# A change to a kernel

A Trainium2 kernel in Tile. Each change is traced through the code before it is run; then its result is given, and at the end why.

## The inputs

From the reference program:

~~~python
D_MODEL = 1024
BATCH = 1
SEQ = 1024
DEPTH = 2
N_MIXERS = 2
N_A = (DEPTH + 1) // 2
N_B = DEPTH // 2
N_META = 16
EXPAND = 2
E_CONV = EXPAND * D_MODEL
CONV_WIDTH = 3
E_MLSTM = EXPAND * D_MODEL
N_HEADS = 4
DV = E_MLSTM // N_HEADS
DK = DV // 2
QK = N_HEADS * DK
CHUNK = 64
RMS_EPS = 1e-6
kernel_name = "hybrid_shortconv_mlstm_interleaved"
_drawn_inputs = setup_inputs
def setup_inputs(seed: int = 0) -> dict:
    key = jax.random.key(seed)
    ks = jax.random.split(key, 12)
    f32 = jnp.float32
    x = jax.random.normal(ks[0], (BATCH, SEQ, D_MODEL), f32)
    meta_tokens = jax.random.normal(ks[1], (N_META, D_MODEL), f32)
    norm_w = 1.0 + 0.05 * jax.random.normal(ks[2], (DEPTH, D_MODEL), f32)
    conv_in_w = jax.random.normal(ks[3], (N_A, D_MODEL, 4 * E_CONV), f32) * D_MODEL ** -0.5
    conv_w = jax.random.normal(ks[4], (N_A, CONV_WIDTH, E_CONV), f32) * CONV_WIDTH ** -0.5
    conv_out_w = jax.random.normal(ks[5], (N_A, E_CONV, D_MODEL), f32) * E_CONV ** -0.5
    n_in = 2 * QK + 3 * E_MLSTM + 2 * N_HEADS
    mlstm_in_w = jax.random.normal(ks[6], (N_B, D_MODEL, n_in), f32) * D_MODEL ** -0.5
    i_bias = 0.1 * jax.random.normal(ks[7], (N_B, N_HEADS), f32)
    f_bias = jnp.linspace(3.0, 6.0, N_HEADS, dtype=f32)[None, :] + 0.1 * jax.random.normal(ks[8], (N_B, N_HEADS), f32)
    mlstm_gate_b = jnp.concatenate([i_bias, f_bias], axis=-1)
    mlstm_head_norm_w = 1.0 + 0.05 * jax.random.normal(ks[9], (N_B, E_MLSTM), f32)
    mlstm_out_w = jax.random.normal(ks[10], (N_B, E_MLSTM, D_MODEL), f32) * E_MLSTM ** -0.5
    final_norm_w = 1.0 + 0.05 * jax.random.normal(ks[11], (D_MODEL,), f32)
    return {"x": x, "meta_tokens": meta_tokens, "norm_w": norm_w, "conv_in_w": conv_in_w,
            "conv_w": conv_w, "conv_out_w": conv_out_w, "mlstm_in_w": mlstm_in_w,
            "mlstm_gate_b": mlstm_gate_b, "mlstm_head_norm_w": mlstm_head_norm_w,
            "mlstm_out_w": mlstm_out_w, "final_norm_w": final_norm_w}
def setup_inputs(seed=0):
    import zlib
    import numpy as np
    out = dict(_drawn_inputs(seed))
    spreads = {}
    factors = {'mlstm_head_norm_w': 4.128}
    for name, (base, spread) in spreads.items():
        noise = np.random.default_rng([zlib.crc32(name.encode()), seed]).standard_normal(out[name].shape)
        drawn = base * np.exp(spread * noise) if base else spread * noise
        out[name] = __import__('jax').numpy.asarray(drawn.astype(out[name].dtype))
    for name, factor in factors.items():
        out[name] = (out[name] * factor).astype(out[name].dtype)
    return out
~~~

## The kernel

This version passes the check below. Parts that the changes do not touch are left out, as marked.

~~~python
from contextlib import ExitStack
from copy import copy
from functools import partial
import concourse.bass as bass
import concourse.tile as tile
from concourse import bass_isa, mybir
from concourse._compat import with_exitstack
F32 = mybir.dt.float32
F16 = mybir.dt.float16
I32 = mybir.dt.int32
AF = mybir.ActivationFunctionType
ALU = mybir.AluOpType
AX = mybir.AxisListType
PSUM = bass.MemoryType.PSUM
DRAM = bass.MemoryType.DRAM
P = 128
# ... lines 17 to 42 left out
def trunk(ctx, tc, hx, wci, wco, wqk, wv, woz, wg, wmo, cw, nw, gb, hnw, fnw, out):
    nc = tc.nc
    const = ctx.enter_context(tc.tile_pool(name="const", bufs=1))
    small = ctx.enter_context(tc.tile_pool(name="small", bufs=4))
    wraw = ctx.enter_context(tc.tile_pool(name="wraw", bufs=3))
    wsum = ctx.enter_context(tc.tile_pool(name="wsum", bufs=2))
    whl = ctx.enter_context(tc.tile_pool(name="whl", bufs=5))
    big = ctx.enter_context(tc.tile_pool(name="big", bufs=1))
    bounce = ctx.enter_context(tc.tile_pool(name="bounce", bufs=4, space=DRAM))
    spreading = {}
    class Largest:
        def __init__(self, mx, name, k=1):
# ... lines 55 to 59 left out
            for i in range(k):
                if "psum" in spreading:
                    t = spreading["psum"](f"all_{name}_{i}")[:, :P]
                    nc.tensor.matmul(t, mx[:, i : i + 1].broadcast_to([P, P]), ident, start=True, stop=True)
                else:
                    row = bounce.tile([1, P], F32, tag="row", name=f"row_{name}_{i}")
                    nc.sync.dma_start(row.rearrange("o (p n) -> (o p) n", n=1), mx[:, i : i + 1])
                    t = spreading["pool"].tile([P, P], F32, tag="all", name=f"all_{name}_{i}")
# ... lines 68 to 80 left out
    def block_scale(mx, t, name):
        e = exponent(mx, name)
        s = small.tile([P, 1], F32, tag="s", name=f"s_{name}", bufs=8)
        inv = small.tile([P, 1], F32, tag="inv", name=f"inv_{name}", bufs=8)
# ... lines 85 to 87 left out
    def times(a, b, name, tag="ds"):
        t = small.tile([P, 1], F32, tag=tag, name=name, bufs=8)
# ... lines 90 to 93 left out
    def split(dst, raw, s, eng=None, only=("hi", "lo")):
# ... lines 95 to 105 left out
    class Unit:
# ... lines 107 to 109 left out
        def put(self, raw, names, tag, only=("hi", "lo")):
# ... lines 111 to 120 left out
                r = self.raws[i] if self.raws else wraw.tile([P, 2, 512], F32, tag="raw", name=f"r{i}_{self.name}")
# ... lines 122 to 133 left out
        def largest_in(self, *quarters):
            if self.mx is None:
                self.mx = small.tile([P, 4], F32, tag="mx4", name=f"mx_{self.name}", bufs=1)
# ... lines 137 to 188 left out
            raw = wraw.tile([P, 2, 512], F32, tag="raw", name=f"raw_{self.name}")[:, 0, :]
# ... lines 190 to 321 left out
    with tc.tile_pool(name="rise", bufs=1, space=PSUM) as p:
# ... lines 323 to 331 left out
    kept_pool = ctx.enter_context(tc.tile_pool(name="keep", bufs=1, side="right", reuse_waits="tile"))
    l0 = ExitStack()
    spreading["pool"] = l0.enter_context(tc.tile_pool(name="largest", bufs=3, side="right", reuse_waits="tile"))
# ... lines 335 to 368 left out
                row = self.r[:n, b : b + 1].broadcast_to([n, P])
                ends = [b * n] + [x for x in (512,) if b * n < x < (b + 1) * n] + [(b + 1) * n]
                for lo, hi in zip(ends, ends[1:]):
                    mm(self.acc[:, lo:hi], row, ident[:n, lo - b * n : hi - b * n], lo // 512 not in self.banks, hi in (512, run.stop * n))
                    self.banks.add(lo // 512)
            return self.acc[:, run.start * n : run.stop * n]
        def beside(self, acc):
            other = copy(self)
            other.acc, other.banks = acc, set()
            return other
        def back(self, rs=None):
            at = self.spread()
            rs = self.tmp.tile([P, self.n * self.blocks], F32, name=f"rs_{self.name}") if rs is None else rs
            nc.scalar.copy(rs, at)
            return rs
    class Normed:
        def __init__(self, pool, i, cols, name, spare=None):
            self.i, self.cols = i, cols
            n = cols[0].stop - cols[0].start
            self.rooms = tiles = [pool.tile([P, 2, 2, 2, n], F32, name=f"u32_{name}_{r}") for r in range(2)]
            self.quarters = [[t[:, kh, :, nh, :] for kh in range(2) for nh in range(2)] for t in tiles]
            self.spare = spare or [pool.tile([P, 2, n], F32, name=f"spare_{name}_{r}") for r in range(2)]
        def tiles(self, x, gs):
            for r in gs:
                for k in range(2):
                    kt = 4 * (x // 2) + 2 * r + k
                    yield self.quarters[r][x][:, k], h[:, kt, self.cols[x % 2]], nws[self.i][:, kt : kt + 1]
        def gain(self, x, gs=(0, 1)):
            for q, hv, w in self.tiles(x, gs):
                nc.scalar.activation(q, hv, AF.Identity, scale=w)
        def scale(self, x, rs, gs=(0, 1), eng=None):
            for q, hv, w in self.tiles(x, gs):
                if eng:
                    eng.tensor_tensor(out=q, in0=q, in1=rs, op=ALU.mult)
                else:
                    nc.vector.scalar_tensor_tensor(out=q, in0=hv, scalar=w, in1=rs, op0=ALU.mult, op1=ALU.mult)
    class Squares:
        def __init__(self, pool, w, name):
            self.pool, self.w, self.name = pool, w, name
            self.room = pool.tile([P, 2, 2, w], F32, name=f"ssq_{name}")
            self.sums, self.terms = [None, None], [[], []]
            self.quarters, self.squares = [], []
        def square(self):
            nh, hv = self.quarters.pop(0)
            if self.sums[nh] is not None:
                sq = self.pool.tile([P, 2, self.w], F32, tag="sq", name=f"sq_{self.name}", bufs=3)
                self.squares.append((nh, sq))
            else:
                self.sums[nh] = sq = self.room[:, nh]
                self.terms[nh].append(sq)
            nc.scalar.activation(sq, hv, AF.Square)
        def add(self, eng):
            nh, sq = self.squares.pop(0)
            o = self.sums[nh]
            eng.tensor_tensor(out=o, in0=o, in1=sq, op=ALU.add)
        def total(self, rstd, nh):
            blocks = rstd.blocks // 2
            terms = self.terms[nh] + [sq for n, sq in self.squares if n == nh]
            self.terms[nh], self.squares = [], [x for x in self.squares if x[0] != nh]
            return [partial(rstd.add, t[:, m, b * rstd.n : (b + 1) * rstd.n], (nh * blocks + b,), False) for t in terms for m in range(2) for b in range(blocks)]
    def pool(stack, name, **kw):
        return stack.enter_context(tc.tile_pool(name=name, reuse_waits="tile", **{"bufs": 1, **kw}))
    cw_sb = const.tile([P, NJ, 3], F32, name="cw_sb")
    nc.sync.dma_start(cw_sb, cw)
    gb_sb = const.tile([64, 1], F32, name="gb_sb")
    nc.sync.dma_start(gb_sb, gb)
    hnw_sb = const.tile([P, NJ], F32, name="hnw_sb")
    nc.sync.dma_start(hnw_sb, hnw)
    fnw_sb = const.tile([P, KT], F32, name="fnw_sb")
    nc.sync.dma_start(fnw_sb, fnw)
    ps0, ahead = ExitStack(), ExitStack()
    with l0:
        psum = pool(ps0, "ps0", bufs=4, space=PSUM)
        cpp = pool(l0, "cp0", bufs=4, side="right")
        t0 = ExitStack()
        ub_b = pool(t0, "ub0b")
        QW = TH // 2
        def v2(t):
            return t.rearrange("p (c n) -> p c n", c=2)
        def acc_tile(name):
# ... lines 449 to 454 stand in the diff
            return acc[:, :, :QW]
        uo0 = [[tuple(p.tile([P, 2, TH], F16, name=f"u0_{r}_{x}_{i}") for x in ("hi", "lo")) for i in range(len(OPS))] for r, p in enumerate((kept_pool, ub_b))]
        cols = [slice(0, TH), slice(TH, TOK)]
        row = pool(t0, "row0")
        cx = row.tile([P, 2 + TOK], F32, name="cx")
        nc.vector.memset(cx[:, 0:2], 0.0)
        cxr = cx[:, 2:].rearrange("p (a n) -> p a n", a=2)
        def row_tile(tag, name):
            return row.tile([P, 2, TH], F32, tag=tag, name=name)
        def copy_out(acc, ds, tag, name):
            t = cpp.tile([P, 528], F32, tag="cp", name=f"{tag}_{name}")[:, :TH]
            nc.scalar.activation(v2(t), used(acc), AF.Identity, scale=ds)
            return t
        with ExitStack() as n0:
            nt = pool(n0, "nt0")
            b12 = tuple(nt.tile([P, 4, TH], F16, name=f"b12_{x}") for x in ("hi", "lo"))
            u32 = Normed(nt, 0, cols, "a")
            u = Operands(
                [
                    (q, {"B12": pair(b12, slice(None), slice(2 * r, 2 * r + 2)), **dict(zip(OPS, uo0[r]))})
                    for r, q in enumerate(u32.quarters)
                ],
                u32.spare,
            )
            rstds = [Rstd(nt, flat(acc_tile(f"psn{nh}")), TH // 5, 5, f"a{nh}") for nh in range(2)]
            held = [u32.quarters[kt % 2][kt // 4 * 2 + 1][:, kt // 2 % 2] for kt in range(KT)]
            def squares(nh, kts):
                for kt in kts:
                    nc.scalar.activation(held[kt], h[:, kt, cols[nh]], AF.Square)
            def plus(a, b, eng=None):
                (eng or nc.vector).tensor_tensor(out=held[b], in0=held[a], in1=held[b], op=ALU.add)
            def total(nh, kts):
                for kt in kts:
                    rstds[nh].add(held[kt], range(5), kt == KT - 1)
            def product(name, *terms):
                acc = acc_tile(f"{name}_xc0")
                for n, (a, b) in enumerate(terms):
                    feed(
                        spans(acc), lambda kt: pair(unit.ops[a], slice(None), slice(kt * P, (kt + 1) * P)),
                        lambda kt, c: pair(u.dst[kt // 2][b], slice(None), kt % 2, c), 4, n == 0,
                    )
                return acc
            with by_hand(mybir.EngineType.PE):
                for kt in range(0, KT, 2):
                    squares(0, (kt, kt + 1))
                    plus(kt, kt + 1)
                    if kt == 2:
                        plus(1, 3)
                    if kt > 0:
                        total(0, (kt + 1,))
                step()
                for kt in range(KT):
                    nc.sync.dma_start(h[:, kt, TH:], hx[:, kt, TH:])
                rstds[0].root()
                squares(1, range(4))
                step()
                plus(0, 1, nc.gpsimd)
                rs0 = rstds[0].back()
                u32.scale(0, rs0, (0,))
                squares(1, (4, 5))
                step()
                plus(2, 3, nc.gpsimd)
                total(1, (1, 3))
                plus(4, 5, nc.gpsimd)
                u32.gain(2, (1,))
                squares(1, (6, 7))
                u32.scale(0, rs0, (1,))
                plus(6, 7)
                u32.scale(2, rs0, (1,), nc.gpsimd)
                total(1, (5, 7))
                step()
                u.hi("P1", 0)
                rstds[1].root()
                u.lo("P1", 0)
                u.hi("P2", 2, (1,))
                rs1 = rstds[1].back()
            with by_hand():
                u.lo("P2", 2, (1,), nc.gpsimd)
                u32.scale(2, rs0, (0,))
                u.hi("P2", 2, (0,))
                u.lo("P2", 2, (0,))
                step()
                unit = take("xc0")
                xt = row_tile("xz", "x_0")
                c11 = product("c11", ("P1", "P1"), ("P2", "P2"))
                c21 = product("c21", ("A21", "P1"), ("P4", "P2"))
                u32.gain(3)
                u32.scale(3, rs1, eng=nc.gpsimd)
                u32.scale(1, rs1)
                u.hi("B12", 1)
                u.lo("B12", 1)
                u.hi("P3", 3)
                u.lo("P3", 3)
                c22 = product("c22", ("A21", "B12"), ("P4", "P3"))
                c12 = product("c12", ("P1", "B12"), ("P2", "P3"))
                nc.scalar.activation(v2(xt[:, 0]), used(c11), AF.Identity, scale=unit.ds)
                step()
                u.t1()
                nc.vector.scalar_tensor_tensor(out=v2(cxr[:, 0]), in0=used(c21), scalar=unit.ds, in1=v2(xt[:, 0]), op0=ALU.mult, op1=ALU.mult)
                u.t2()
                u.t3(nc.gpsimd)
                step()
                u.hi("P6", 4)
                u.lo("P6", 4)
                step()
                u.hi("P5", 0)
                u.lo("P5", 0)
                c2 = copy_out(c22, unit.ds, "c2", "xc0")
                nc.scalar.activation(v2(xt[:, 1]), used(c12), AF.Identity, scale=unit.ds)
                nc.gpsimd.tensor_tensor(out=cxr[:, 1], in0=c2, in1=xt[:, 1], op=ALU.mult)
                u.t4(nc.gpsimd)
                u.hi("P7", 1)
                u.lo("P7", 1)
                step()
# ... lines 569 to 574 stand in the diff
            unit = take(name)
            ops = unit.ops
            ds = unit.ds
            step()
            step()
            def run(x, acc, fresh):
                i = OPS.index(x)
                feed(spans(acc), lambda kt: pair(ops[x], slice(None), slice(kt * P, (kt + 1) * P)), lambda kt, c: pair(uo0[kt // 2][i], slice(None), kt % 2, c), 4, fresh)
            x = acc_tile(f"x_{name}")
            w = acc_tile(f"w_{name}")
            run("P1", x, True)
            p1 = copy_out(x, ds, "p1", name)
            run("P2", w, True)
            on11(w, ds, p1)
            step()
            run("P6", x, False)
            u2 = copy_out(x, ds, "u2", name)
            run("P5", w, True)
            p5 = copy_out(w, ds, "p5", name)
            step()
            run("P7", x, False)
            u3 = copy_out(x, ds, "u3", name)
            nc.gpsimd.tensor_tensor(out=u3, in0=u3, in1=p5, op=ALU.add)
            on22(u3)
            run("P3", w, False)
            on12(w, ds, u2)
            step()
            run("P4", x, False)
            on21(x, ds)
        def axpy(dst, acc, ds, addend):
            nc.vector.scalar_tensor_tensor(out=v2(dst), in0=used(acc), scalar=ds, in1=v2(addend), op0=ALU.mult, op1=ALU.add)
        def conv_tile(j, g, between):
            if j > 0:
                xt = row_tile("xz", f"x_{j}")
                c2 = []
                project(
                    f"xc{j}",
                    lambda acc, ds, p: axpy(xt[:, 0], acc, ds, p),
                    lambda acc, ds, p: (
                        axpy(xt[:, 1], acc, ds, p),
                        nc.gpsimd.tensor_tensor(out=cxr[:, 1], in0=c2[0], in1=xt[:, 1], op=ALU.mult),
                    ),
                    lambda acc, ds: nc.vector.scalar_tensor_tensor(out=v2(cxr[:, 0]), in0=used(acc), scalar=ds, in1=v2(xt[:, 0]), op0=ALU.mult, op1=ALU.mult),
                    lambda t: c2.append(t),
                )
            between()
            if j == NJ - 1:
                for un in range(2):
                    units[f"co3_{un}"].largest()
            yh = row_tile("y", f"y_{j}")
            y = yh.rearrange("p a n -> p (a n)")
            nc.scalar.activation(y, cx[:, 2:], AF.Identity, scale=cw_sb[:, j, 2:3])
            for k in (1, 2):
                nc.vector.scalar_tensor_tensor(out=y, in0=cx[:, 2 - k : 2 - k + TOK], scalar=cw_sb[:, j, 2 - k : 3 - k], in1=y, op0=ALU.mult, op1=ALU.add)
            zt = row_tile("xz", f"z_{j}")
            b2 = []
            def gate(i, acc, ds, p):
                axpy(zt[:, i], acc, ds, p)
                nc.scalar.activation(zt[:, i], zt[:, i], AF.Silu)
                nc.gpsimd.tensor_tensor(out=yh[:, i], in0=yh[:, i], in1=zt[:, i], op=ALU.mult)
                if i == 1:
                    nc.gpsimd.tensor_tensor(out=g[:, 1], in0=b2[0], in1=yh[:, 1], op=ALU.mult)
            project(
                f"zb{j}",
                lambda acc, ds, p: gate(0, acc, ds, p),
                lambda acc, ds, p: gate(1, acc, ds, p),
                lambda acc, ds: nc.vector.scalar_tensor_tensor(out=v2(g[:, 0]), in0=used(acc), scalar=ds, in1=v2(yh[:, 0]), op0=ALU.mult, op1=ALU.mult),
                lambda t: b2.append(t),
            )
        class Lane:
            def __init__(self, ops, new, pieces, quarter):
                self.ops, self.new, self.pieces, self.quarter = ops, new, pieces, quarter
        def add_product(name, groups, inv_g, copies, hook=None, direct_in=None, order=None):
            by_products = isinstance(inv_g, dict)
            taken = {}
            for un, gi in order or [(un, gi) for un in range(2) for gi in range(len(groups))]:
                lanes = groups[gi]
                if un not in taken:
                    unit = units.pop(f"{name}_{un}") if by_products else take(f"{name}_{un}")
                    taken[un] = unit.ops, None if by_products else times(unit.inv, inv_g, f"ds_{name}_{un}")
# ... lines 655 to 691 left out
                run("P1", lanes, x, True)
                via_copy(lanes, x, 0, 0, "p1")
                done("P1")
                run("P2", lanes, w, True)
                direct(lanes, w, 0, 0)
                done("P2", (0, 0))
                run("P6", lanes, x, False)
                via_copy(lanes, x, 0, 1, "u2")
                done("P6")
                if len(lanes) == 1 and not order:
                    w = tiles("v")
                run("P5", lanes, w, True)
                direct(lanes, w, 1, 1)
                done("P5")
                run("P7", lanes, x, False)
                via_copy(lanes, x, 1, 1, "u3")
                done("P7", (1, 1))
                run("P3", lanes, w, False)
                direct(lanes, w, 0, 1)
                done("P3", (0, 1))
                run("P4", lanes, x, False)
                direct(lanes, x, 1, 0)
                done("P4", (1, 0))
        def whole_lane(ops, m):
            return Lane(
                ops, lambda name: used(acc_tile(name)),
                lambda acc: [[(acc[:, c], m, slice(c * QW, (c + 1) * QW), True) for c in range(2)]],
                lambda un, mh, nh: v2(h[:, mh * 4 + un * 2 + m, cols[nh]]),
            )
        def part_lane(ops, split):
            n = split[0].stop - split[0].start
            return Lane(
                ops, lambda name: acc_tile(name)[:, :, :n],
                lambda acc: [[(acc[:, m], m, slice(None), True)] for m in range(2)],
                lambda un, mh, nh: h[:, mh * 4 + un * 2 : mh * 4 + un * 2 + 2, split[nh]],
            )
        def copy_two(acc, ds, name):
            n = acc.shape[2]
            t = cpp.tile([P, 528], F32, tag="cp", name=name)[:, : 2 * n].rearrange("p (a n) -> p a n", a=2)
            nc.scalar.activation(t, acc, AF.Identity, scale=ds)
            return t
        def ops_in(t):
            return {x: pair(t, slice(None), i) for i, x in enumerate(OPS)}
        part_ops = [{x: pair(uo0[0][i], slice(None), slice(None), c) for i, x in enumerate(OPS)} for c in (slice(0, 264), slice(264, 520))]
        def conv_out(G, inv_g):
            add_product(f"co{G}", [[whole_lane(ops_in(gt), m) for m in range(2)]], inv_g, copy_two)
        def group_ops(G, g32, mxg):
            s, inv = block_scale(mxg, WT, f"g{G}")
            if G == 3:
                flat = g32.rearrange("p e a n -> p e (a n)")
                for cs, ops in zip(SPLIT0, part_ops):
                    moving_ops([([flat[:, 2 * kh : 2 * kh + 2, c] for kh in range(2) for c in cs], ops)], s, nc.gpsimd)
            else:
                moving_ops([([g32[:, 2 * kh : 2 * kh + 2, i, :] for kh in range(2) for i in range(2)], ops_in(gt))], s)
            return inv
        pending = None
        invs = {}
        def between():
            if pending is not None:
                invs[pending[0]] = group_ops(*pending)
        for j in range(NJ):
            jj = j % 4
            if jj == 0:
                g_new = tmp.tile([P, 4, 2, TH], F32, tag="g32", name=f"g32_{j}")
                m_new = small.tile([P, 4], F32, tag="mxg", name=f"mxg_{j}", bufs=2)
            if j == NJ - 1:
                early = pool(ahead, "ahead", side="right")
                for un in range(2):
                    unit = units[f"co3_{un}"]
                    unit.raws = [early.tile([P, 2, 512], F32, name=f"early_{un}_{i}") for i in range(2)]
                    unit.load()
            conv_tile(j, g_new[:, jj], between)
            absmax(m_new[:, jj : jj + 1], g_new[:, jj].rearrange("p a n -> p (a n)"))
            if pending is not None:
                G = pending[0]
                pending = None
                if G < 2:
                    conv_out(G, invs[G])
            if jj == 3:
                pending = (j // 4, g_new, m_new)
# ... lines 772 to 777 stand in the diff
        uo = tuple(ub.tile([P, 7, 4, HALF], F16, name=f"u1_{x}") for x in ("hi", "lo"))
        um = ub.tile([P, KT, 48], F16, name="um")
        nc.gpsimd.memset(um, 0.0)
        u_ops = {x: pair(uo, slice(None), i) for i, x in enumerate(OPS)}
        meta = slice(0, NMETA)
        halves = [slice(NMETA, NMETA + HALF), slice(NMETA + HALF, TOK)]
        free = [t for ops in uo0[0] for t in ops]
        def kept_tile(dtype=F16, n=TOK):
            t = free.pop().rearrange("p a n -> p (a n)")
            return (t.bitcast(F32) if dtype == F32 else t)[:, :n]
        kt_ = tuple([kept_tile() for _ in range(2)] for _ in range(2))
        qt = tuple([kept_tile(n=SEQ) for _ in range(2)] for _ in range(2))
        qd = {c: kept_tile(F32, 2 * CHUNK).rearrange("p (a n) -> p a n", a=2) for c in range(1, NC)}
        spots = [kept_tile(F32, TOK // 2) for _ in range(3)]
        w_tiles = [t[:, :HALF] for t in spots]
        def kept_at(which, mh, nh):
            t, off = {"k": (kt_, NMETA), "q": (qt, 0)}[which]
            return tuple(x[mh][:, off + nh * HALF : off + (nh + 1) * HALF] for x in t)
        qkv = const.tile([P, 1], F32, name="qkv")
        nc.vector.memset(qkv, QKV_SCALE)
        def keep(dst, t, eng=None):
            nc.scalar.copy(dst[0], t)
            (eng or nc.gpsimd).tensor_tensor(out=dst[1], in0=t, in1=dst[0], op=ALU.subtract)
        def keep_acc(dst, acc):
            nc.scalar.activation(dst[0], acc, AF.Copy, scale=QKV_SCALE)
            nc.vector.scalar_tensor_tensor(out=dst[1], in0=acc, scalar=QKV_SCALE, in1=dst[0], op0=ALU.mult, op1=ALU.subtract)
        def plain(ops, mh, kt, sl=slice(0, P)):
            x = (("P1", "P2"), ("A21", "P4"))[mh][kt // 4]
            o = (kt % 4) * P
            return pair(ops[x], slice(None), slice(o + sl.start, o + sl.stop))
        def meta_products(ops, pm, opened=False):
            for mh in range(2):
                for kt in range(KT):
                    w = plain(ops, mh, kt)
                    first, last = mh == 0 and kt == 0, mh == 1 and kt == KT - 1
                    mm(pm[:, mh * 48 : (mh + 1) * 48], w[0], um[:, kt, :], first and not opened, False)
                    mm(pm[:, mh * 48 : mh * 48 + NMETA], w[1], um[:, kt, 0:NMETA], False, last)
        def meta_keys(pm, name):
            pm = pm.rearrange("p (m n) -> p m n", m=2)
            k32 = small.tile([P, 2, NMETA], F32, tag="k32", name=name, bufs=2)
            nc.scalar.activation(k32, pm[:, :, 32:48], AF.Identity, scale=qkv)
            nc.vector.scalar_tensor_tensor(out=k32, in0=pm[:, :, 0:NMETA], scalar=qkv, in1=k32, op0=ALU.mult, op1=ALU.add)
            for mh in range(2):
                keep(tuple(x[mh][:, :NMETA] for x in kt_), k32[:, mh])
        dram = l1.enter_context(tc.tile_pool(name="dram1", bufs=1, space=DRAM))
        e_d = dram.tile([NH, TOK], F32, name="e_d")
        m_d = dram.tile([NH, TOK], F32, name="m_d")
        i_d = dram.tile([NH, TOK], F32, name="i_d")
        blocks = [(NMETA + b * P, P) for b in range(8)] + [(0, NMETA)]
        acol, wcol, decay = (
            spots[2][:, start : start + a * n].rearrange("p (a n) -> p a n", a=a)
            for start, a, n in ((CHUNK + P, 9, NH), (CHUNK + P + 9 * NH, 9, NH), (CHUNK + P + 18 * NH, NH, NC - 2))
        )
        def decays(hd, room):
            dec = room[:, : SEQ - CHUNK].rearrange("p (c n) -> p c n", c=NC - 1)
            nc.sync.dma_start(room[:, : SEQ - CHUNK], i_d[hd : hd + 1, NMETA + CHUNK :].partition_broadcast(P))
            return dec
        def room(x):
            t = uo[0][:, OPS.index(x)]
            return t[:, 0:2], t[:, 2:4]
        units["co3_1"].rooms = {"a": room("P7"), "b": room("P4"), "c": room("P3"), "d": room("P6")}
        ds3 = {}
        for un in range(2):
            unit = units[f"co3_{un}"]
            if un == 0:
                ready("co3_0")
            else:
                unit.scales()
                for i in range(4):
                    unit.sum(i)
                unit.operands("a")
                unit.operands("d")
            ds = times(unit.inv, invs[3], f"ds_co3_{un}")
            for part in range(2):
                ds3[un, part] = ds
        ahead.close()
        g_unit = take("g")
        dsg = times(g_unit.inv, inv_u[1], "dsg")
        nt = pool(l0, "nt1", side="right")
        sqs = [Squares(nt, 264 - 8 * part, f"b{part}") for part in range(2)]
# ... lines 858 to 867 left out
        rstds, rs, at = [None, None], [None, None], [None, None]
# ... lines 869 to 872 left out
        def totals(part, nh, then=None, behind=0):
            if rstds[part] is None:
                rstds[part] = Rstd(nt, flat(acc_tile(f"psm{part}")), (88, 128)[part], (6, 4)[part], f"b{part}")
# ... lines 876 to 932 left out
        with by_hand(mybir.EngineType.PE):
# ... lines 934 to 937 left out
            acc = {x: acc_tile(f"{x}0") for x in "qk"}
            pg = acc_tile("pg")
# ... lines 940 to 1017 left out
            sq_rooms = [nt.tile([P, 2, 264], F32, tag="sq", name=f"d_{i}", bufs=3).rearrange("p a n -> p (a n)").bitcast(F16) for i in range(3)]
# ... lines 1019 to 1024 left out
            v_unit.largest()
            rows = [t.rearrange("p a b c n -> p (a b c n)") for t in u32.rooms]
            left = [t[:, 3 * TOK :] for t in rows]
            rows = [t[:, i * TOK : (i + 1) * TOK] for t in rows for i in range(3)]
            gate, real = sqs[0].room.rearrange("p a b n -> p (a b n)")[: 32 + NH, :TOK], slice(NMETA, TOK)
            m, e_row, logf, b, i_row = (rows[i][:NH] for i in (0, 1, 3, 4, 5))
            ga = rows[3][32 : 32 + NH]
            zero, ne = rs[1][:NH, : CHUNK + NMETA], left[0][:NH, :NC]
            for cols, src in ((real, pg.rearrange("p c n -> p (c n)")), (meta, pgm)):
                nc.scalar.activation(gate[:, cols], src[: 32 + NH], AF.Identity, scale=dsg[: 32 + NH], bias=gb_sb[: 32 + NH])
                nc.vector.scalar_tensor_tensor(out=gate[:, cols], in0=src[64 : 96 + NH], scalar=dsg[: 32 + NH], in1=gate[:, cols], op0=ALU.mult, op1=ALU.add)
            logi, gf = gate[:NH], gate[32 : 32 + NH]
            u.hi("P4", 2)
            u.lo("P4", 2, eng=pool_)
            nc.scalar.activation(ga, gf, AF.Abs)
            run("q", "P3", 1)
            km = rstds[1].acc[:, 512 + 128 : 512 + 128 + 96]
            meta_products(k_unit.ops, km, True)
            nc.scalar.activation(ga, ga, AF.Exp, scale=-1.0)
            table(AF.Ln)
            nc.vector.memset(zero, 0.0)
            v_unit.scales()
            v_unit.sum(0)
            v_unit.sum(1)
            run("k", "P6", 0)
            copy_acc("k", 0, of["k", 0, 1])
            nc.scalar.activation(ga, ga, AF.Ln, bias=1.0)
            table(AF.Exp)
            axpy("k", 1, of["k", 0, 1])
            nc.vector.scalar_tensor_tensor(out=logf, in0=gf, scalar=0.0, in1=ga, op0=ALU.min, op1=ALU.subtract)
            nc.vector.tensor_tensor_scan(out=m, data0=logf, data1=logi, initial=0.0, op0=ALU.add, op1=ALU.max)
            nc.sync.dma_start(m_d, m)
            run("q", "P6", 0)
            copy_acc("q", 0, of["q", 0, 1])
            axpy("q", 1, of["q", 0, 1])
            seg = [slice(0 if c == 0 else NMETA + c * CHUNK, NMETA + (c + 1) * CHUNK) for c in range(NC)]
            for s in seg:
                nc.vector.tensor_tensor_scan(out=b[:, s], data0=logf[:, s], data1=zero[:, : s.stop - s.start], initial=0.0, op0=ALU.add, op1=ALU.add)
            kept("k", 0, 1)
            v_unit.operands("a", "hi")
            run("k", "P7", 0)
            axpy("k", 0, of["k", 1, 1])
            nc.vector.tensor_tensor(out=e_row, in0=m, in1=b, op=ALU.subtract)
            nc.sync.dma_start(e_d, e_row)
            a_row, w_row = logi, gate[32 : 32 + NH]
            for c, s in enumerate(seg[: NC - 1]):
                nc.vector.tensor_scalar(out=ne[:, c : c + 1], in0=e_row[:, s.stop - 1 : s.stop], scalar1=-1.0, scalar2=None, op0=ALU.mult)
            nc.vector.tensor_tensor(out=a_row, in0=logi, in1=b, op=ALU.subtract)
            for s in seg[1:]:
                nc.scalar.activation(i_row[:, s], e_row[:, s], AF.Exp, scale=-1.0, bias=m[:, s.start - 1 : s.start])
            nc.sync.dma_start(i_d[:, seg[1].start :], i_row[:, seg[1].start :])
            dec = decays(0, left[1])
            run("q", "P7", 0)
            for c, s in enumerate(seg[: NC - 1]):
                nc.scalar.activation(w_row[:, s], a_row[:, s], AF.Exp, bias=ne[:, c : c + 1])
            axpy("q", 0, of["q", 1, 1])
            v_unit.operands("a", "lo")
            run("k", "P4", 0)
            keep_acc(kept_at("k", 1, 0), acc["k"][:, 0])
            kept("q", 0, 1)
            kept("k", 1, 1)
            for c in range(1, NC - 1):
                nc.sync.dma_start(decay[:, :, c - 1], i_d[:, seg[c].stop - 1].partition_broadcast(P))
            run("q", "P4", 0)
            nc.scalar.activation(qd[1][:, 1], acc["q"][:, 0, CHUNK:], AF.Copy, scale=QKV_SCALE)
            keep_acc(kept_at("q", 1, 0), acc["q"][:, 0])
            kept("q", 1, 1)
            pa = pg[:, 0].rearrange("p (b h) -> p b h", h=64)
            for i, (s0, sn) in enumerate(blocks[:8]):
                nc.tensor.transpose(pa[:sn, i, : 32 + NH], gate[:, s0 : s0 + sn], ident[: 32 + NH, : 32 + NH])
            pam = pg[:, 1, : 32 + NH]
            nc.tensor.transpose(pam[:NMETA], gate[:, meta], ident[: 32 + NH, : 32 + NH])
            for t, x in ((acol, slice(0, NH)), (wcol, slice(32, 32 + NH))):
                nc.vector.tensor_copy(t[:, :8, :], pa[:, :, x])
                nc.vector.tensor_copy(t[:NMETA, 8, :], pam[:NMETA, x])
            for c in range(1, NC):
                nc.gpsimd.tensor_tensor(out=qd[c], in0=qd[c], in1=dec[:, c - 1 : c].broadcast_to([P, 2, CHUNK]), op=ALU.mult)
            meta_keys(km, "k32_0")
            v_unit.sum(2)
            v_unit.sum(3)
# ... lines 1105 to 1110 stand in the diff
        return psum.tile([P, 512], F32, tag="acc", name=name)
    def s_tile(name):
        return psum.tile([P, 512], F32, tag="s", name=name)
    spreading["psum"] = s_tile
    tmp = pool(l1, "tmp1")
    def w_tile(name):
        return tmp.tile([P, HALF], F32, tag="w", name=name, bufs=4)
    def project(name, sc, on11, on12, on21, on22, fresh_tile=w_tile, tokens_out=False, extra=None, during=None):
        unit = take(name)
        ops, s = unit.ops, unit.s
        ds = sc(unit)
        step()
        step()
        def run(x, acc, fresh):
            if not tokens_out:
                feed([(acc, slice(None))], lambda kt: pair(ops[x], slice(None), slice(kt * P, (kt + 1) * P)), lambda kt, c: pair(u_ops[x], slice(None), kt, c), 4, fresh)
                return
            for kt in range(4):
                for q, (a, b) in enumerate(PASSES):
                    for t in range(4):
                        mm(
                            acc[:, t * P : (t + 1) * P], u_ops[x][b][:, kt, t * P : (t + 1) * P], ops[x][a][:, kt * P : (kt + 1) * P],
                            fresh and kt == 0 and q == 0 and t == 0, kt == 3 and q == 2,
                        )
        def copy_out(acc, tag):
            t = fresh_tile(f"{tag}_{name}")
            nc.scalar.activation(t, acc, AF.Identity, scale=ds)
            return t
        x = acc_tile(f"x_{name}")
        w = acc_tile(f"w_{name}")
        def axpy(acc, t):
            nc.vector.scalar_tensor_tensor(out=t, in0=acc, scalar=ds, in1=t, op0=ALU.mult, op1=ALU.add)
            return t
        run("P1", x, True)
        p1 = copy_out(x, "p1")
        run("P2", w, True)
        on11(axpy(w, p1))
        step()
        if during:
            during()
        run("P6", x, False)
        u2 = copy_out(x, "u2")
        run("P5", w, True)
        p5 = copy_out(w, "p5")
        step()
        run("P7", x, False)
        u3 = copy_out(x, "u3")
        nc.gpsimd.tensor_tensor(out=u3, in0=u3, in1=p5, op=ALU.add)
        on22(u3)
        run("P3", w, False)
        on12(axpy(w, u2))
        step()
        run("P4", x, False)
        on21(x, ds)
        if extra:
            extra(ops)
        return s
    n32 = [tmp.tile([P, 4, HALF], F32, name=f"n32_{i}") for i in range(2)]
    NR = 64 + NMETA
    v_m, kw_m, p_m = (spots[0].bitcast(F16)[:NR, i : i + n] for i, n in ((0, DV), (DV, 256), (DV + 256, CHUNK)))
    one_m = one.tile([NR, 1], F16, name="one_m")
    for t in (v_m, kw_m, p_m):
        nc.gpsimd.memset(t, 0.0)
    nc.vector.memset(one_m, 1.0)
    nc.vector.memset(one_m[32:64], 0.0)
    ones16 = one.tile([P, 1], F16, name="ones16")
    nc.vector.memset(ones16, 1.0)
    def q_or_k(hd, which, ip=None):
        if which == 0:
            dec = decays(hd, ip.tile([P, SEQ - CHUNK], F32, name=f"dec{hd}"))
        def at(mh, nh):
            return kept_at("qk"[which], mh, nh)
        def kept(mh, nh):
            def f(v):
                keep(at(mh, nh), v)
                if which == 0:
                    for c, run in ((1, slice(CHUNK, HALF)),) if nh == 0 else ((2, slice(0, CHUNK)), (3, slice(CHUNK, HALF))):
                        nc.gpsimd.tensor_tensor(out=qd[c][:, mh], in0=v[:, run], in1=dec[:, c - 1], op=ALU.mult)
            return f
        def kept_acc(acc, ds):
# ... lines 1191 to 1206 left out
    def score_units(hd, s_q, s_k):
        mx = small.tile([P, 2, 2], F32, tag="mxqk", name=f"mxqk{hd}", bufs=1)
# ... lines 1209 to 1213 left out
        e = small.tile([P, 2], I32, tag="eqk", name=f"eqk{hd}", bufs=1)
        nc.vector.tensor_scalar(out=e, in0=mq.bitcast(I32), scalar1=0x7F800000, scalar2=None, op0=ALU.bitwise_and)
        c = small.tile([P, 3], F32, tag="cqs", name=f"cqs{hd}", bufs=2)
# ... lines 1217 to 1220 left out
        kq = small.tile([P, 1], F32, tag="kq", name=f"kq{hd}", bufs=2)
# ... lines 1222 to 1235 left out
    def values(hd, at, during):
        v = tuple(at.tile([P, 8, DV], F16, name=f"v{x}_{hd}") for x in ("hi", "lo"))
        kv = small.tile([P, 2], F32, tag="kv", name=f"kv{hd}", bufs=2)
# ... lines 1239 to 1271 left out
        km = small.tile([P, 1], F32, tag="km", name=f"km{hd}", bufs=2)
        nc.vector.tensor_tensor(out=km, in0=kv[:, 0:1], in1=kv[:, 1:2], op=ALU.min)
        fix = small.tile([P, 2], F32, tag="fix", name=f"fix{hd}", bufs=2)
# ... lines 1275 to 1277 left out
    class Attention:
# ... lines 1279 to 1305 left out
        def decayed_queries(self, c):
            t = tuple(self.at.tile([P, 2, CHUNK], F16, tag=f"qd{x}", name=f"qd{x}{self.hd}_{c}", bufs=2) for x in ("hi", "lo"))
            split(t, qd[c], self.c_q)
            self.qdc[c] = t
        def weights(self, c):
# ... lines 1311 to 1330 left out
            p = tuple(at.tile([P, CHUNK + P], F16, tag=f"p{x}", name=f"p{x}{hd}_{c}", bufs=3) for x in ("hi", "lo"))
# ... lines 1332 to 1343 left out
        def state(self, v, c):
            hd, at = self.hd, self.at
            ps = [acc_tile(f"st{hd}_{c}_{i}") for i in range(2)]
# ... lines 1347 to 1362 left out
            t = tuple(at.tile([P, 2, DV], F16, tag=f"st{x}", name=f"st{x}{hd}_{c}", bufs=2) for x in ("hi", "lo"))
# ... lines 1364 to 1377 left out
            nk = at.tile([P, 2], F32, tag="nk", name=f"nk{hd}_{c}", bufs=2)
# ... lines 1379 to 1382 left out
        def own(self, v, c):
            num = [acc_tile(f"num{self.hd}_{c}_{i}").rearrange("p (a n) -> p a n", a=2) for i in range(2)]
# ... lines 1385 to 1486 left out
    def whole_lane(ops, m):
        return Lane(
            ops, acc_tile, lambda acc: [[(acc, m, slice(None), True)]],
            lambda un, mh, nh: h[:, mh * 4 + un * 2 + m, halves[nh]],
        )
    def part_lane(ops, split):
        return Lane(
            ops, lambda name: acc_tile(name).rearrange("p (a n) -> p a n", a=2),
# ... lines 1495 to 1497 left out
    def last_products(gates, zp, gp):
# ... lines 1499 to 1570 left out
        with by_hand(mybir.EngineType.PE):
            following = units[f"mo{hd}_1"]
            following.load()
            x, w = acc_tile("x_z_last"), acc_tile("w_z_last")
# ... lines 1575 to 1591 left out
            v = acc_tile("v_z_last")
# ... lines 1593 to 1710 left out
    for hd in range(NH):
        with ExitStack() as st:
# ... lines 1713 to 1722 left out
            zp = pool(st, f"zp{hd}", bufs=8)
            mxh = small.tile([P, 8], F32, tag="mxh", name=f"mxh{hd}", bufs=2)
# ... lines 1725 to 1793 left out
~~~

## The check

Each version is built for the chip and then run in the instruction-level simulator with its race detector on. The run must end, and the outputs must be finite and agree with the reference within bounds. A version can fail by a data race, a semaphore race, a deadlock, NaN or inf, wrong values, a read of memory that it has not written, or a refusal by the build. The simulator fills memory that was never written with NaN and refuses most reads of bytes that still belong to an earlier tile. Tile gives a tile its slot at its first write; tiles of one tag take their slots in the order in which the code first writes them, while other ready work may be reordered; a deadlock over slots is found when the kernel is built.

## Change 1, to the kernel above

~~~diff
--- before.py
+++ after.py
@@ -449,6 +449,7 @@
             return psum.tile([P, 2, 512], F32, tag="acc", name=name)
         def flat(t):
             return t.rearrange("p c n -> p (c n)")
+        spreading["psum"] = lambda name: acc_tile(name)[:, 0]
         def spans(acc):
             return [(acc[:, c, :QW], slice(c * QW, (c + 1) * QW)) for c in range(2)]
         def used(acc):
@@ -569,6 +570,9 @@
                 step()
                 u.hi("P4", 2)
                 u.lo("P4", 2)
+        ps0.close()
+        psum = pool(ps0, "ps0m", bufs=3, space=PSUM)
+        spreading["psum"] = lambda name: psum.tile([P, P], F32, tag="s", name=name, bufs=2)
         tmp = pool(t0, "tmp0")
         gt = tuple(tmp.tile([P, 7, 2, TH], F16, name=f"g_{x}") for x in ("hi", "lo"))
         def project(name, on11, on12, on21, on22):
@@ -772,6 +776,9 @@
         between()
         conv_out(2, invs[2])
         t0.close()
+        ps0.close()
+        psum = pool(ps0, "ps0e", bufs=4, space=PSUM)
+        spreading["psum"] = lambda name: acc_tile(name)[:, 0]
         l1 = ExitStack()
         ctx.push(l1)
         ub = pool(l1, "ub1")
@@ -1105,6 +1112,7 @@
             for step_ in "bcd":
                 v_unit.operands(step_)
         ps0.close()
+        del spreading["psum"]
         psum = pool(l1, "ps1", bufs=4, space=PSUM)
     one = pool(l1, "one1")
     def acc_tile(name):
~~~

### Trace

1. Hunks in order.
   - Hunk 1 sets `spreading["psum"]` to `acc_tile(name)[:, 0]`, in tag "acc" of ps0.
   - Hunk 2 closes ps0 and opens "ps0m", with "acc" at `bufs=3` and a new tag "s" of [P, P] with `bufs=2`.
   - Hunk 3 closes that and opens "ps0e" with `bufs=4`; the lambda is again `acc_tile(name)[:, 0]`.
   - Hunk 4 deletes the key before "ps1".
   - In effect `Largest` leaves its DMA path (`bounce` row, "largest" pool) for `nc.tensor.matmul(t, mx[...].broadcast_to([P, P]), ident, ...)`.

2. Is the space legal? An "acc" tile is 2 x 512 x 4 = 4096 bytes, or two banks. ps0 uses 4 x 2 = 8 banks. ps0m uses 3 x 2 plus 2 x 1 (512 bytes padded to a bank) = 8. ps0e uses 8. The Trainium skill gives 8 banks of 2 KiB per partition, so all three fit exactly.

3. Is the new matmul sound? Its output is `acc_tile(name)[:, 0][:, :P]`, 128 fp32 columns in one bank. Each value is the sum over k of mx[k] * ident[k, n] = mx[n]. The skill says a first matmul clears the written bits of a whole bank; the bank belongs to this tile alone, so no other group is damaged.

4. Do the names resolve? Both lambdas read `psum` or `acc_tile` late, and each replacement pool is bound before the next use. After `del spreading["psum"]`, only the pools "ps1" and `one` and two functions are made before `spreading["psum"] = s_tile`. No printed `Largest` falls in that gap.

5. First phase, four slots: psn0 and psn1 are live until `rstds[1].back()`, leaving two for "all" tiles. Later c11, c21, c22 and c12 take all four. The next `step()` comes after the activation that reads `used(c11)`, so a slot comes free from code already written. All four products are read before `ps0.close()`.

6. Middle phase with three "acc" slots: `project` holds x and w, which fit. `conv_out` passes two `whole_lane`s, each making its own tile, so x and w come to four tiles (`tiles` itself is left out). The second w would wait for a slot. Lane 0 could still run P6, P7 and P4 if the scheduler brings that ready work forward, and no printed `by_hand` surrounds this loop. This is a risk, not a certain cycle.

7. Does an "all" tile outlive a swap? `units[f"co3_{un}"].largest()` runs in ps0m, while `unit.scales()` for co3_1 runs after ps0e opens. Whether the reduction sits in `Largest.__init__` or in a later method is in left-out lines; this stays open.

8. Last phase, ps0e, four "acc" slots. The printed tiles are psm0 and psm1 (`flat(acc_tile(f"psm{part}"))`), q0 and k0 (`acc = {x: acc_tile(f"{x}0") for x in "qk"}`), and `pg = acc_tile("pg")`. At `v_unit.largest()`, which are still live?
   - pg is read by the gate activation just below, and written again through `pa` and `pam` near the end.
   - psm1 is used as `km = rstds[1].acc[:, 512 + 128 : ...]` and read by `meta_keys(km, "k32_0")` near the end.
   - q0 gets `run("q", "P3", 1)`, P6, P7 and P4 afterwards.
   - k0 gets P6, P7 and P4 afterwards.

   That is four tiles in four slots, even with psm0 already gone.

9. `v_unit.largest()` now needs a fifth "acc" tile for its matmul; before the change it used the "largest" SBUF pool. Could it wait safely for one of the four? The section stands inside `with by_hand(mybir.EngineType.PE):`, which by its name holds PE to written order. The all_v matmul then precedes `run("q", "P3", 1)` and every later q, k, km and pg write on PE. A slot comes free only after those later instructions, and they stand behind the matmul that waits for the slot. The cycle closes with no timing involved.

10. Does something printed break it? `acc_tile` in this phase still draws from ps0e, and `ps0.close()` comes only after the block. The bodies of `by_hand` and `Unit.largest` are left out, but `v_unit.scales()` follows and needs the maximum, and the name matches `Largest`. Nothing printed gives v another room.

11. Ranking: the slot cycle at `v_unit.largest()` holds on every schedule that keeps PE order, so it leads. The three-slot `conv_out` points to the same kind of failure, and step 7 is only possible. The forecast is a deadlock over PSUM slots, found at build.

Verdict before the run: it deadlocks (chance of passing: 8 in 100).

### Result

The version deadlocked.

~~~text
DeadlockException: Deadlock detected!
Tile r1_co2_1_9031 (needed by I-9032, InstDMACopy from kernel.py::122) is waiting for a slot of tag 'raw' of pool 'wraw' (bufs=3); all of that tag's slots are held by r0_co2_0_8748, r0_co2_1_9029, r1_co2_0_8750.
Tile all_co2_0_0_8757 (needed by I-8758, InstMatmult from kernel.py::63) is waiting for a slot of tag 's' of pool 'ps0m' (bufs=2); all of that tag's slots are held by all_co3_0_0_8734, all_co3_1_0_8741.
If the tiles on a line above must be live at the same time, raise bufs= for their tag or give some of them another tag.
  line 1797, in kernel: with tile.TileContext(nc, schedule_with_timeline_sim=True) as tc:
~~~

## Trying a fix

Tag 's' has `bufs=2`, and all_co3_0_0 and all_co3_1_0 hold both slots. `units[f"co3_{un}"].largest()` writes them while j == NJ - 1. Printed `unit.scales()` for co3_1 comes after `t0.close()`. `conv_out(2, invs[2])` lies between and needs all_co2_0_0. The 'raw' line likely follows: its three holders await co2's scales. Hunk 2 set this off by replacing the three-slot "largest" pool. The matmul's result must leave PSUM at once, so `Largest` copies it there; this also serves values that cross the swap. Step 9's full ps0e is the same slip: psm1, pg, q0 and k0 use all eight banks, so hunk 3's lambda has no room and must go. Late `s_tile` results stay in PSUM, as "largest" is then closed.

~~~diff
--- before.py
+++ after.py
@@ -62,4 +62,8 @@
                     t = spreading["psum"](f"all_{name}_{i}")[:, :P]
                     nc.tensor.matmul(t, mx[:, i : i + 1].broadcast_to([P, P]), ident, start=True, stop=True)
+                    if "pool" in spreading:
+                        held = spreading["pool"].tile([P, P], F32, tag="all", name=f"held_{name}_{i}")
+                        nc.scalar.copy(held, t)
+                        t = held
                 else:
                     row = bounce.tile([1, P], F32, tag="row", name=f"row_{name}_{i}")
@@ -779,5 +783,5 @@
         ps0.close()
         psum = pool(ps0, "ps0e", bufs=4, space=PSUM)
-        spreading["psum"] = lambda name: acc_tile(name)[:, 0]
+        del spreading["psum"]
         l1 = ExitStack()
         ctx.push(l1)
@@ -1113,5 +1117,5 @@
                 v_unit.operands(step_)
         ps0.close()
-        del spreading["psum"]
+        del spreading["pool"]
         psum = pool(l1, "ps1", bufs=4, space=PSUM)
     one = pool(l1, "one1")
~~~

Each PSUM spread now ends at its copy, so co3 holds two of three "largest" slots and leaves one for co2, as in the passing kernel. Under ps0e the DMA path returns, so no fifth "acc" tile arises. No space is added. The new risks are a ScalarE copy inside an ordered `by_hand()` section that waits for a slot, and three "acc" slots in `conv_out(2, invs[2])`. Passing is more likely than not. Chance of passing: 70 in 100.

The patched version passed the check.

The pass bears out that handing each maximum on to SBUF at once ends the reported slot wait; the patched version was not run on a chip. The patch cures the fault. It gives up part of the change: under ps0e the maxima take the DMA path again. That part was not tested alone, so "must go" is not proven. What reads the maxima for the 'raw' tiles was guessed at left-out lines.

## Why change 1 failed

The deciding rule is the one that the message applies: a tag has `bufs` slots, and a further tile waits until the last use of an earlier tile has run. Before the change, the DMA path put these maxima in the SBUF pool "largest", whose `bufs=3` left one slot beside the two held early. Why their readers cannot move ahead rests partly on left-out lines.

On a chip. The build stops while the instructions are being ordered, so no program exists and nothing reaches a chip.

The trace in hindsight. The outcome was right, but the deciding place was not the one reported. Step 9 put the cycle at `v_unit.largest()` in ps0e, while the build stopped at co2 under ps0m. Step 11's "holds on every schedule that keeps PE order" rests on the left-out bodies of `by_hand` and `Unit.largest`; the patched version took the matmul out of that phase, so no run tested it alone. Step 2 counted the banks of tag "s", but no step counted its tiles against `bufs=2`. Step 7 saw that co3's maxima might be read late, yet asked only about the pool swap. Step 5 keeps psn0 too long: its last printed use is `rstds[0].back()`, not `rstds[1].back()`, so from there its slot is free; this did not bear on the result. Step 6's doubt did not come true: the patched version passes with three "acc" slots in `conv_out`.

To carry over. When a change moves tiles to another tag, count how many are still held when a further one must be written. Either the tag has a slot for each of them, or a held tile must be released first, for example by a copy to another pool that has room.
